# A change to a kernel

A Trainium2 kernel in raw Bass. Each change is traced through the code before it is run; then its result is given, and at the end why.

## The inputs

From the reference program:

~~~python
D_MODEL = 2048
BATCH = 1
SEQ = 256
DEPTH = 2
CHUNK = 64
N_MIXERS = 2
N_LAYERS_A = (DEPTH + 1) // 2
N_LAYERS_B = DEPTH // 2
HEAD_DIM = 64
N_Q_HEADS = D_MODEL // HEAD_DIM
N_KV_HEADS = max(4, N_Q_HEADS // 8)
GQA_GROUP = N_Q_HEADS // N_KV_HEADS
WINDOW = 128
WIN_CHUNKS = WINDOW // CHUNK
QKV_WIDTH = (N_Q_HEADS + 2 * N_KV_HEADS) * HEAD_DIM
SGU_CHUNK = 128
SGU_WIDTH = D_MODEL
SGU_GROUPS = 16
SGU_GROUP_DIM = SGU_WIDTH // SGU_GROUPS
D_FF = -(-8 * D_MODEL // (3 * 256)) * 256
N_MOD = 6
EPS = 1e-6
NEG_INF = -1e30
kernel_name = "hybrid_swa_sink_gmlp_adaln_trunk"
_drawn_inputs = setup_inputs
def setup_inputs(seed: int = 0) -> dict:
    key = jax.random.key(seed)
    ks = jax.random.split(key, 20)
    f32 = jnp.float32
    D = D_MODEL
    T = SGU_CHUNK
    nrm = lambda k, shape, s: jax.random.normal(k, shape, f32) * s
    return {
        "x": nrm(ks[0], (BATCH, SEQ, D), 1.0),
        "c": nrm(ks[1], (BATCH, D), 1.0),
        "w_ada": nrm(ks[2], (DEPTH, D, N_MOD * D), 0.5 * D ** -0.5),
        "b_ada": nrm(ks[3], (DEPTH, N_MOD * D), 0.02),
        "attn_w_qkv": nrm(ks[4], (N_LAYERS_A, D, QKV_WIDTH), D ** -0.5),
        "attn_q_gain": 1.0 + nrm(ks[5], (N_LAYERS_A, HEAD_DIM), 0.05),
        "attn_k_gain": 1.0 + nrm(ks[6], (N_LAYERS_A, HEAD_DIM), 0.05),
        "attn_sinks": nrm(ks[7], (N_LAYERS_A, N_Q_HEADS), 0.5),
        "attn_w_o": nrm(ks[8], (N_LAYERS_A, N_Q_HEADS * HEAD_DIM, D), (N_Q_HEADS * HEAD_DIM) ** -0.5),
        "sgu_w_in": nrm(ks[9], (N_LAYERS_B, D, 2 * SGU_WIDTH), D ** -0.5),
        "sgu_v_gain": 1.0 + nrm(ks[10], (N_LAYERS_B, SGU_WIDTH), 0.05),
        "sgu_w_s": nrm(ks[11], (N_LAYERS_B, SGU_GROUPS, T, T), T ** -0.5),
        "sgu_b_s": 1.0 + nrm(ks[12], (N_LAYERS_B, SGU_GROUPS, T), 0.05),
        "sgu_w_out": nrm(ks[13], (N_LAYERS_B, SGU_WIDTH, D), SGU_WIDTH ** -0.5),
        "ffn_w_gate": nrm(ks[14], (DEPTH, D, D_FF), D ** -0.5),
        "ffn_w_up": nrm(ks[15], (DEPTH, D, D_FF), D ** -0.5),
        "ffn_w_down": nrm(ks[16], (DEPTH, D_FF, D), D_FF ** -0.5),
    }
def setup_inputs(seed=0):
    import zlib
    import numpy as np
    out = dict(_drawn_inputs(seed))
    spreads = {}
    factors = {'attn_q_gain': 8.0,
     'attn_k_gain': 8.0,
     'attn_sinks': 8.0,
     'sgu_v_gain': 6.197,
     'sgu_b_s': 5.385}
    for name, (base, spread) in spreads.items():
        noise = np.random.default_rng([zlib.crc32(name.encode()), seed]).standard_normal(out[name].shape)
        drawn = base * np.exp(spread * noise) if base else spread * noise
        out[name] = __import__('jax').numpy.asarray(drawn.astype(out[name].dtype))
    for name, factor in factors.items():
        out[name] = (out[name] * factor).astype(out[name].dtype)
    return out
~~~

## The kernel

This version passes the check below. Parts that the changes do not touch are left out, as marked.

~~~python
from contextlib import ExitStack
import numpy as np
import concourse.bass as bass
from concourse import mybir
from concourse.alu_op_type import AluOpType as ALU
F32 = mybir.dt.float32
F32R = mybir.dt.float32r
ACT = mybir.ActivationFunctionType
AX = mybir.AxisListType
P = 128
D = 2048
S = 256
DT = D // P
FF = 5632
HEAD = 64
HEADS = D // HEAD
KV_HEADS = 4
PAIRS = HEADS // 2
NWIN = S // HEAD
GROUPS = 16
EPS = 1e-6
NMOD = 6
SH1, SC1, G1, SH2, SC2, G2 = range(NMOD)
RING = 8
KC = 2
NB = 512
BT = NB // P
SPLIT = 4
KI = DT // KC
AHEAD = 4
ADA_BLOCKS = NMOD * D // NB
ADA_PER_VECTOR = D // NB
MOD_COLS = NMOD * D // P
PHASES = [4, 4, 3]
QKV_BLOCKS = (HEADS + 2 * KV_HEADS) * HEAD // NB
OUT_BLOCKS = D // NB
def scores_after(j):
    group, t = divmod(j, PAIRS // KV_HEADS)
    return 8 * (group + 2) + 1 + 2 * t
SCORES_AT = {scores_after(j): j for j in range(PAIRS)}
OUT_AT = {scores_after(j) + 1: j for j in range(PAIRS)}
TURN_AT = {scores_after(j) + 3: j for j in range(PAIRS)}
VALUES_AT = {scores_after(j) + 4: j for j in range(PAIRS)}
STAT_AT = {scores_after(4 * g) - 1: g for g in range(KV_HEADS)}
OUT_ORDER = [(0, 0), (0, 1), (0, 2), (1, 0), (1, 1), (1, 2), (0, 3), (1, 3)]
OUT_DONE = {53: 0, 55: 1, 63: 2, 71: 3}
ATTN_UNITS = ([(b, k) for b in range(QKV_BLOCKS) for k in range(KI)] +
              [(QKV_BLOCKS + b, 2 * k + n) for b, k in OUT_ORDER for n in range(2)] +
              [(QKV_BLOCKS + b, k) for b in (2, 3) for k in range(KI)])
V_TURN_AT = {33 + 7 * k: k for k in range(4)}
MIX_AT = {35 + 7 * k: k for k in range(4)}
PARTED_BLOCKS = 5 * ADA_PER_VECTOR
PRO_ITEMS = 2 * ADA_PER_VECTOR * KI
def weave(units, steps, free=2):
    done = [min(steps, steps * (u + 1) // (units - free)) for u in range(units)]
    return [b - a for a, b in zip([0] + done, done)]
ATTN_RATES = [(4, 2), (21, 3.0), (56, 2.7), (70, 2.6), (72, 0)]
def weave_rates(rates, steps):
    per_unit = []
    for end, rate in rates:
        per_unit += [rate] * (end - len(per_unit))
    total, done, out = sum(per_unit), 0.0, []
    for r in per_unit:
        out.append(int((done + r) * steps / total + 1e-6) - int(done * steps / total + 1e-6))
        done += r
    return out
ATTN_STEPS = weave_rates(ATTN_RATES, 3 * ADA_PER_VECTOR * DT)
BODY_STEPS = [0, 0, 1, 1, 2, 1, 1, 2, 1, 1, 2, 1, 1, 2, 0, 0]
BODY_SUM_AFTER = 11
def ada_parts(q):
    return 2 if q < PARTED_BLOCKS else 1
def ring_order(steps):
    order, taken = [], 0
    for u, n in enumerate(steps):
        order.append(("w", u))
        for _ in range(n):
            if taken % KC == 0:
                order.append(("a", taken // KC))
            taken += 1
    return order
class Stretch:
    def __init__(self, before, units, steps, block_units, repeat=1):
        self.units, self.steps, self.repeat, self.block_units = units, steps, repeat, block_units
        self.order = ring_order(steps)
        self.per_body = len(self.order)
        self.ada_items = sum(steps) // KC
        self.item0, self.unit0, self.block0, self.ada0 = before
        self.end = (self.item0 + self.per_body * repeat, self.unit0 + units * repeat,
                    self.block0 + units // block_units * repeat, self.ada0 + self.ada_items * repeat)
    def place(self, r, i=0):
        return (self.item0 + r) % RING, (self.item0 + r) // RING + 1 + (self.per_body // RING) * i
    def places(self, kind, i=0):
        return {n: self.place(r, i) for r, (k, n) in enumerate(self.order) if k == kind}
    def sums_after(self):
        done, found = 0, {}
        for u, n in enumerate(self.steps):
            for _ in range(n):
                done += 1
                if done % DT == 0:
                    found[max(u - 2, 0)] = done // DT - 1
        return found
def plan():
    attn = Stretch((PRO_ITEMS, 0, 0, PRO_ITEMS), 72, ATTN_STEPS, 8)
    at = attn.end
    ffns = []
    for layer in range(2):
        if layer:
            sgu = Stretch(at, 96, weave(96, 128), 8)
            at = sgu.end
        phases = []
        for ph, blocks in enumerate(PHASES):
            woven = layer == 0 or ph == 0
            up = Stretch(at, 16, BODY_STEPS if woven else [0] * 16, 8, blocks)
            n = 8 * blocks
            down = Stretch(up.end, n, weave(n, ([32, 32, 16] if layer == 0 else [0] * 3)[ph], (2, 2, 8)[ph]), 2 * blocks)
            at = down.end
            phases.append((up, down))
        ffns.append(phases)
    return attn, ffns[0], sgu, ffns[1]
ATTN, FFN0, SGU, FFN1 = plan()
FFN = [FFN0, FFN1]
SUMS_BY = [PRO_ITEMS // KI + sum(at <= u for at in ATTN.sums_after()) for u in range(ATTN.units)]
A_COUNT = [PAIRS, PAIRS + sum(PHASES) + 4]
A_SGU = PAIRS + sum(PHASES)
OUT_TURNS = [FFN1[2][1].block_units * (b + 1) + 2 for b in range(4)]
NORM_BLOCKS = [0, 4, 7, 14]
V_BLOCKS = 10
HT = 2
HP = DT // HT
def trunk(nc, x_in, c_in, w_ada, b_ada, w_qkv, q_gain, k_gain, sinks, w_o, w_in, v_gain, w_s, b_s, w_out,
          w_gate, w_up, w_down, const_tiles, const_slopes, out):
    ctx = ExitStack()
    with ctx:
        def sb(name, shape, dt=F32):
            return ctx.enter_context(nc.sbuf_tensor(name, shape, dt))
        def sem(name):
            return ctx.enter_context(nc.semaphore(name))
        x = sb("x", [P, DT, S])
        h_hi = sb("h_hi", [P, DT, S], F32R)
        h_lo = sb("h_lo", [P, DT, S], F32R)
        a_hi = sb("a_hi", [P, DT, S], F32R)
        a_lo = sb("a_lo", [P, DT, S], F32R)
        ring = [sb(f"ring{s}", [P, KC, NB]) for s in range(RING)]
        w_hi = [sb(f"w_hi{s}", [P, KC, NB], F32R) for s in range(SPLIT)]
        w_lo = [sb(f"w_lo{s}", [P, KC, NB], F32R) for s in range(SPLIT)]
        ada = sb("ada", [P, 2, 2, NB])
        consts = sb("consts", [P, 5, P])
        ident, ones, head_ones, dist, mask = (consts[:, i, :] for i in range(5))
        slopes = sb("slopes", [P, PAIRS])
        sinkt = sb("sinkt", [P, PAIRS])
        mod = sb("mod", [P, 2 * MOD_COLS])
        bias_t = sb("bias_t", [P, 2 * MOD_COLS])
        c_act = sb("c_act", [P, DT])
        vgain = sb("vgain", [P, DT])
        gains = sb("gains", [P, 2])
        kgain = sb("kgain", [P, 1])
        epst = sb("epst", [P, 1])
        root = sb("root", [P, S])
        rstd = sb("rstd", [P, S])
        small = sb("small", [P, 80])
        qrstd, qroot, smax, den, inv = (small[:, a:b] for a, b in ((0, 16), (16, 32), (32, 36), (36, 40), (40, 44)))
        negmax, expsum, sinkexp = ([small[:, a + 4 * i:a + 4 * i + 4] for i in range(2)] for a in (44, 52, 60))
        vroot, vrstd = small[:, 68:70], small[:, 70:72]
        sink_row = sb("sink_row", [1, HEADS])
        work = sb("work", [P, 10752])
        def area(start, *shape):
            n = int(np.prod(shape))
            v = work[:, start:start + n]
            if len(shape) == 2:
                v = v.rearrange("p (a b) -> p a b", a=shape[0])
            if len(shape) == 3:
                v = v.rearrange("p (a b c) -> p a b c", a=shape[0], b=shape[1])
            return v
        x_tok = area(0, 2, D)
        rows = area(4096, 4, P)
        sq = area(4608, BT, S)
        parts = area(5632, BT, S)
        xr = [area(6656, BT, S), area(7680, BT, S)]
        xr_piece = [area(6656 + HT * S * i, HT, S) for i in range(4)]
        hf_piece = [area(8704 + HT * S * i, HT, S) for i in range(4)]
        gate, hid = xr
        x_out = [area(0, 2, NB), area(1024, 2, NB)]
        qbd = area(0, PAIRS // KV_HEADS, NWIN, P)
        kdup = area(2048, KV_HEADS, S)
        vtok = area(3072, NWIN, S)
        pt = [area(4096 + 512 * i, NWIN, P) for i in range(2)]
        sc = [area(5120 + 512 * i, NWIN, P) for i in range(2)]
        pr = [area(6144 + 512 * i, NWIN, P) for i in range(2)]
        qsq = area(7168, BT, S)
        vpad = area(8192, 2, S + HEAD)
        kraw = area(8832, 2, S)
        ksq = area(9344, 2, S)
        abias = [area(9856 + P * i, P) for i in range(2)]
        krstd = area(10112, 512)
        vbuf = area(0, DT, S)
        bs_b = [area(4096, 4, P), area(10240, 4, P)]
        ugate, yf = xr
        ws_raw = [area(8704, 4, P), area(9216, 4, P)]
        ws_t = area(9728, 4, P)
        acc = ctx.enter_context(nc.psum_tensor("acc", [P, 2, BT, S], F32))
        aux = ctx.enter_context(nc.psum_tensor("aux", [P, 4, 512], F32))
        ADA_COLS = aux[:, 3, 0:2 * MOD_COLS]
        TURNED = aux[:, 1, 0:256]
        MIXED = aux[:, 0:2, :].rearrange("p b (t s) -> p (b t) s", t=2)
        VSTAT = aux[:, 2, 0:2]
        QSTAT = aux[:, 3, 2 * MOD_COLS:2 * MOD_COLS + 16]
        consts_loaded = sem("consts_loaded")
        rows_loaded = sem("rows_loaded")
        x_loaded = sem("x_loaded")
        loaded = [sem(f"loaded{s}") for s in range(RING)]
        kdup_loaded = sem("kdup_loaded")
        ws_loaded = [sem("ws_loaded0"), sem("ws_loaded1")]
        out_stored = [sem("out_stored0"), sem("out_stored1")]
        hi_made = sem("hi_made")
        lo_made = sem("lo_made")
        units_done = sem("units_done")
        ada_steps = sem("ada_steps")
        ada_summed = sem("ada_summed")
        mod_made = sem("mod_made")
        acc_read = [sem("acc_read0"), sem("acc_read1")]
        eps_made = sem("eps_made")
        c_made = sem("c_made")
        vecs_loaded = sem("vecs_loaded")
        vecs_copied = sem("vecs_copied")
        bias_made = sem("bias_made")
        rows_turned = sem("rows_turned")
        kgain_made = sem("kgain_made")
        x_turned = sem("x_turned")
        x_copied = sem("x_copied")
        out_turned = sem("out_turned")
        out_copied = sem("out_copied")
        squared = sem("squared")
        x_updated = sem("x_updated")
        tile_squared = sem("tile_squared")
        parts_made = sem("parts_made")
        stat_summed = sem("stat_summed")
        root_made = sem("root_made")
        rstd_made = sem("rstd_made")
        xr_made = sem("xr_made")
        hf_made = sem("hf_made")
        h_hi_made = sem("h_hi_made")
        h_made = sem("h_made")
        att_cleared = sem("att_cleared")
# ... lines 244 to 278 left out
        def mod_col(layer, m, tile):
            return layer * MOD_COLS + m * DT + tile
        def vector_made(layer, m):
            return (layer * NMOD + m + 1) * ADA_PER_VECTOR
        def rows_over(ap, n):
            return ap.unsqueeze(1).to_broadcast([P, n, ap.shape[1]])
        def v_tokens(k):
            return area(BT * S * k, 2, NB)
        @block.sync
        def _(sp):
            def groups_of(w):
                return w.rearrange("(g k p) n -> g p k n", k=KC, p=P)
# ... lines 291 to 293 left out
            def columns(v, b):
                return v[:, :, bass.ds(NB * b, NB)]
            held = [None] * RING
            def send(slot, source, kind, number):
                if held[slot] is not None and held[slot][0] == "w":
                    sp.wait_ge(lo_made, held[slot][1] + 1)
                elif held[slot] is not None:
                    sp.wait_ge(ada_steps, KC * held[slot][1] + KC)
                sp.dma_start(ring[slot][:], source).then_inc(loaded[slot], 16)
                held[slot] = (kind, number)
            def send_body(st, unit_source, i=0):
                q0 = st.ada0 // KI
                for r, (kind, n) in enumerate(st.order):
                    slot = st.place(r)[0]
                    if kind == "w":
                        send(slot, unit_source(n, i), "w", st.unit0 + st.units * i + n)
                    else:
                        layer, b = divmod(q0 + n // KI, ADA_BLOCKS)
                        send(slot, columns(ada_v[layer][n % KI], b + i), "a", st.ada0 + st.ada_items * i + n)
# ... lines 313 to 315 left out
            def attn_unit(n, i):
                b, k = ATTN_UNITS[n]
                if b == 0:
                    return columns(qkv_v[k], QKV_BLOCKS - 1)
                return columns(qkv_v[k], b - 1) if b < QKV_BLOCKS else columns(wo_v[k], b - QKV_BLOCKS)
            def sgu_unit(n, i):
                b, k = divmod(n, KI)
                if b < 2 * OUT_BLOCKS:
                    return columns(win_v[k], (b + OUT_BLOCKS) % (2 * OUT_BLOCKS))
                return columns(wout_v[k], b - 2 * OUT_BLOCKS)
            def send_ffn(layer):
                for ph, (up, down) in enumerate(FFN[layer]):
                    def up_unit(n, i):
                        return columns((gate_v, up_v)[n // KI][layer][n % KI], PHASES[0] * ph + i)
                    def down_unit(n, i):
                        b, k = divmod(n, down.block_units)
                        return columns(down_v[layer][BT // KC * PHASES[0] * ph + k], b)
# ... lines 333 to 371 left out
        def _(act):
# ... lines 373 to 387 left out
            def square_block(n, source):
                if n:
                    act.wait_ge(parts_made, n)
                for sub in (1, 2):
                    if n == NORM_BLOCKS[sub] + 3:
                        act.wait_ge(stat_summed, sub + 1)
                nc.scalar.activation(sq, source, ACT.Square).then_inc(squared, 1)
            def square_x(sub, b):
                square_block(NORM_BLOCKS[sub] + b, x[:, 4 * b:4 * b + 4, :])
# ... lines 397 to 401 left out
            nc.scalar.copy(bias_t[:], TURNED[:, 2 * DT:2 * DT + 2 * MOD_COLS])
            nc.scalar.copy(sinkt[:], TURNED[:, 240:240 + PAIRS]).then_inc(vecs_copied, 1)
            for b in range(4):
                act.wait_ge(x_copied, b + 1)
                square_x(0, b)
            def square_tiles(sub, block):
                act.wait_ge(parts_made, NORM_BLOCKS[sub] + 3)
                for t in range(BT):
                    if t < BT - 1:
                        act.wait_ge(x_updated, (BT - 1) * (sub - 1) + t + 1)
                    else:
                        act.wait_ge(acc_read[block % 2], block // 2 + 1)
                    nc.scalar.activation(sq[:, t, :], x[:, DT - BT + t, :], ACT.Square).then_inc(tile_squared, 1)
            def norm_root(sub):
                act.wait_ge(stat_summed, sub + 1)
                act.wait_ge(eps_made, 1)
                nc.scalar.activation(root[:], aux[:, 2, 0:S], ACT.Sqrt, bias=epst[:], scale=1.0 / D)\
                    .then_inc(root_made, 1)
# ... lines 420 to 433 left out
            def start_norm(sub):
                if sub:
                    norm_root(sub)
                modulate(sub, 0)
                modulate(sub, 1)
            def split_hi(st, u, i=0):
                slot, round_ = st.places("w", i)[u]
                unit = st.unit0 + st.units * i + u
                act.wait_ge(loaded[slot], 16 * round_)
                if st.unit0 + u >= SPLIT:
                    act.wait_ge(units_done, unit + 1 - SPLIT)
                nc.scalar.copy(w_hi[u % SPLIT][:], ring[slot][:]).then_inc(hi_made, 1)
            def split_stretch(st, after_last, after_unit, i=0, norm=None, later=lambda u: None):
                for u in range(st.units):
                    if u == (AHEAD - 1 if st.unit0 else 1):
                        after_last()
                    if u >= AHEAD:
                        after_unit(u - AHEAD)
                    split_hi(st, u, i)
                    if norm is not None and 2 <= u - 1 < HP:
                        modulate(norm, u - 1)
                    if u >= AHEAD:
                        later(u - AHEAD)
            norm_root(0)
            def read_kv():
                act.wait_ge(units_done, 8)
                act.wait_ge(att_cleared, 1)
                nc.scalar.copy(kraw, acc[:, 0, 0:2, :])
                nc.scalar.activation(ksq, acc[:, 0, 0:2, :], ACT.Square)
                nc.scalar.copy(vpad[:, :, HEAD:], acc[:, 0, 2:4, :]).then_inc(acc_read[0], 1)
# ... lines 464 to 476 left out
            def bias_of(j):
                if j >= 2:
                    act.wait_ge(biased, j - 1)
                nc.scalar.activation(abias[j % 2], dist, ACT.Copy, scale=slopes[:, j:j + 1]).then_inc(abias_made, 1)
            def exps(j):
                act.wait_ge(negmax_made, j + 1)
                if j >= 2:
                    act.wait_ge(p_turned, j - 1)
                for n in range(NWIN):
                    k0 = HEAD if n == 0 else 0
                    nc.scalar.activation(pr[j % 2][:, n, k0:], sc[j % 2][:, n, k0:], ACT.Exp,
                                         bias=negmax[j % 2][:, n:n + 1], accum_out=expsum[j % 2][:, n:n + 1])
                nc.scalar.activation(sinkexp[j % 2], negmax[j % 2], ACT.Exp, bias=sinkt[:, j:j + 1])\
                    .then_inc(exp_made, 1)
            def copy_turned(j):
                act.wait_ge(p_turned, j + 1)
                if j >= 2:
                    act.wait_ge(o_summed, j - 1)
                nc.scalar.copy(pt[j % 2], aux[:, 1, :].rearrange("p (n q) -> p n q", n=NWIN)).then_inc(p_copied, 1)
            def o_hi(j):
                act.wait_ge(o_summed, j + 1)
                nc.scalar.copy(a_hi[:, j, :], aux[:, 2, S * (j % 2):S * (j % 2) + S]).then_inc(a_hi_made, 1)
            def after_out(b, block, sub):
                act.wait_ge(acc_read[block % 2], block // 2 + 1)
                square_x(sub, b)
            def attn_after(u):
# ... lines 503 to 522 left out
                if u in TURN_AT:
                    copy_turned(TURN_AT[u])
                if u in VALUES_AT:
                    o_hi(VALUES_AT[u])
                if u in STAT_AT:
                    act.wait_ge(q_summed, STAT_AT[u] + 1)
                    nc.scalar.activation(qroot, QSTAT, ACT.Sqrt, bias=epst[:], scale=1.0 / HEAD)\
                        .then_inc(q_root, 1)
                if u in SCORES_AT:
# ... lines 532 to 534 left out
                    exps(j)
                    if j + 1 < PAIRS:
                        bias_of(j + 1)
            def out_after(u):
                if u in OUT_DONE:
                    after_out(OUT_DONE[u], QKV_BLOCKS + OUT_DONE[u], 1)
            split_stretch(ATTN, lambda: start_norm(0), out_after, norm=0, later=attn_after)
            def ffn(layer, start):
                sub, a0 = 2 * layer + 1, A_COUNT[layer]
                after_last = start
                for ph, (up, down) in enumerate(FFN[layer]):
                    gp, upp = up.block0 % 2, (up.block0 + 1) % 2
                    def after_up(i):
                        act.wait_ge(acc_read[upp], (up.block0 + 1) // 2 + 1 + i)
                        nc.scalar.copy(a_hi[:, bass.ds(4 * i, 4), :], hid).then_inc(a_hi_made, 1)
                    def after_gate(i):
                        act.wait_ge(units_done, up.unit0 + up.units * i + 8)
                        act.wait_ge(acc_read[upp], (up.block0 + 1) // 2 + i)
                        nc.scalar.activation(gate, acc[:, gp], ACT.Silu).then_inc(acc_read[gp], 1)
                    def body(i, after_last, norm):
                        def after_unit(u):
                            if u == 7:
                                after_gate(i)
                        split_stretch(up, after_last, after_unit, i, sub if norm else None)
                    body(0, after_last, ph == 0)
                    with act.Fori(1, up.repeat) as i:
                        body(i, lambda: after_up(i - 1), False)
                    def after_down(u):
                        b, s = divmod(u, down.block_units)
                        if ph == 2 and s == down.block_units - 1 and layer == 0:
                            after_out(b, down.block0 + b, 2)
                        if ph == 2 and layer == 1 and u in OUT_TURNS:
                            store_block(OUT_TURNS.index(u))
                    split_stretch(down, lambda: after_up(up.repeat - 1), after_down)
                    after_last = lambda: None
            def store_block(b):
                act.wait_ge(out_turned, b + 1)
                if b >= 2:
                    act.wait_ge(out_stored[b % 2], 16)
                nc.scalar.copy(x_out[b % 2], aux[:, 0:2, :]).then_inc(out_copied, 1)
            def next_norm(sub, last_block):
                def f():
                    square_tiles(sub, last_block)
                    start_norm(sub)
                return f
# ... lines 580 to 615 left out
        def _(dve):
            def reduce_block(n, b, read_by, times):
                dve.wait_ge(squared, n + 1)
                if times:
                    dve.wait_ge(read_by, times)
                nc.vector.tensor_reduce(out=parts[:, b, :], in_=sq.rearrange("p t s -> p s t"), axis=AX.X,
                                        op=ALU.add).then_inc(parts_made, 1)
            def reduce_x(sub, b):
                reduce_block(NORM_BLOCKS[sub] + b, b, *((vstat_summed, 1) if sub == 3 else (stat_summed, sub)))
            def ada_step(q, s, slot, round_, looped, after_loop, i=0):
                parts_n = ada_parts(q)
                into = ada[:, 0 if looped else q % 2, s % parts_n, :]
                if s % KC == 0:
                    dve.wait_ge(loaded[slot], 16 * round_)
                weight, scale = ring[slot][:, s % KC, :], c_act[:, s:s + 1]
                if s < parts_n:
                    if looped or after_loop or q >= 2:
                        dve.wait_ge(ada_summed, q + i - (0 if looped or after_loop else 1))
                    nc.vector.tensor_scalar(into, weight, scale, None, ALU.mult).then_inc(ada_steps, 1)
                else:
                    dve.wait_ge(ada_steps, DT * (q + i) + s - parts_n + 1)
                    nc.vector.scalar_tensor_tensor(out=into, in0=weight, scalar=scale, in1=into,
                                                   op0=ALU.mult, op1=ALU.add).then_inc(ada_steps, 1)
            def make_mod(q, i=0):
                cols = bass.ds(BT * q + BT * i, BT)
                dve.wait_ge(ada_summed, q + i + 1)
                nc.vector.tensor_tensor(mod[:, cols], ADA_COLS[:, cols], bias_t[:, cols], ALU.add)\
                    .then_inc(mod_made, 1)
            def update_x(layer, m, b, block, end_unit, by_tile=False):
                g = mod_col(layer, m, 4 * b)
                dve.wait_ge(units_done, end_unit)
                dve.wait_ge(mod_made, vector_made(layer, m))
                for t in range(BT):
                    xt = x[:, 4 * b + t, :]
                    last = nc.vector.scalar_tensor_tensor(out=xt, in0=acc[:, block % 2, t, :],
                                                          scalar=mod[:, g + t:g + t + 1], in1=xt,
                                                          op0=ALU.mult, op1=ALU.add)
                    if by_tile and t < BT - 1:
                        last.then_inc(x_updated, 1)
                last.then_inc(acc_read[block % 2], 1)
            def norm_x(sub, k):
                n = HP * sub + k
                if k == 0:
                    dve.wait_ge(root_made, sub + 1)
                    nc.vector.reciprocal(rstd[:], root[:]).then_inc(rstd_made, 1)
                    dve.wait_ge(rstd_made, sub + 1)
                if k >= 4:
                    dve.wait_ge(hf_made, n - 3)
                nc.vector.tensor_tensor(xr_piece[k % 4], x[:, HT * k:HT * k + HT, :], rows_over(rstd[:], HT), ALU.mult)\
                    .then_inc(xr_made, 1)
            def h_lo_of(sub, k):
                dve.wait_ge(h_hi_made, HP * sub + k + 1)
                nc.vector.tensor_tensor(h_lo[:, HT * k:HT * k + HT, :], hf_piece[k % 4],
                                        h_hi[:, HT * k:HT * k + HT, :].bitcast(F32), ALU.subtract).then_inc(h_made, 1)
            def start_norm(sub):
                if sub:
                    norm_x(sub, 0)
                    norm_x(sub, 1)
                h_lo_of(sub, 0)
                if sub:
                    norm_x(sub, 2)
                h_lo_of(sub, 1)
            def start_first():
                make_mod(PRO_ITEMS // KI - 1)
                start_norm(0)
            def split_lo(st, u, i=0):
                slot = st.places("w")[u][0]
                dve.wait_ge(hi_made, st.unit0 + st.units * i + u + 1)
                nc.vector.tensor_tensor(w_lo[u % SPLIT][:], ring[slot][:], w_hi[u % SPLIT][:].bitcast(F32),
                                        ALU.subtract).then_inc(lo_made, 1)
            def split_stretch(st, after_last, after_unit, i=0, looped=False, after_loop=False,
                              norm=None, later=lambda u: None):
                step, sums = 0, st.sums_after()
                if looped:
                    sums = {BODY_SUM_AFTER: 0} if st.ada_items else {}
                for u in range(st.units):
                    if u == (AHEAD - 1 if st.unit0 else 1):
                        after_last()
                    if u >= AHEAD:
# ... lines 695 to 727 left out
            def norm_k():
                dve.wait_ge(vecs_loaded, 16 * 9)
                nc.vector.scalar_tensor_tensor(out=kgain[:], in0=gains[:, 0:1], scalar=HEAD ** -0.5,
                                               in1=gains[:, 1:2], op0=ALU.mult, op1=ALU.mult).then_inc(kgain_made, 1)
                dve.wait_ge(k_root, 1)
                nc.vector.reciprocal(krstd, krstd).then_inc(k_recip, 1)
                dve.wait_ge(k_recip, 1)
                dve.wait_ge(kgain_made, 1)
                kf = kraw.rearrange("p m s -> p (m s)")
                nc.vector.scalar_tensor_tensor(out=kf, in0=kf, scalar=kgain[:], in1=krstd,
                                               op0=ALU.mult, op1=ALU.mult).then_inc(k_normed, 1)
            def softmax_in(j):
                t, n_pairs = j % 4, PAIRS // KV_HEADS
                dve.wait_ge(scored, j + 1)
                dve.wait_ge(abias_made, j + 1)
                if j >= 2:
                    dve.wait_ge(exp_made, j - 1)
                for n in range(NWIN):
                    k0 = HEAD if n == 0 else 0
                    last = nc.vector.scalar_tensor_tensor(
                        out=sc[j % 2][:, n, k0:], in0=aux[:, 0, P * n + k0:P * n + P],
# ... lines 749 to 756 left out
            def softmax_out(j):
                dve.wait_ge(exp_made, j + 1)
                nc.vector.tensor_tensor(den, expsum[j % 2], sinkexp[j % 2], ALU.add).then_inc(den_made, 1)
                dve.wait_ge(den_made, j + 1)
                nc.vector.reciprocal(inv, den).then_inc(inv_made, 1)
                dve.wait_ge(inv_made, j + 1)
                nc.vector.tensor_tensor(pr[j % 2], pr[j % 2], inv.unsqueeze(2).to_broadcast([P, NWIN, P]), ALU.mult)\
                    .then_inc(probs_made, 1)
            def o_lo(j):
                dve.wait_ge(a_hi_made, j + 1)
                nc.vector.tensor_tensor(a_lo[:, j, :], aux[:, 2, S * (j % 2):S * (j % 2) + S],
                                        a_hi[:, j, :].bitcast(F32), ALU.subtract).then_inc(a_made, 1)
            def after_out(layer, m, b, block, end_unit, sub):
                last_block = b == OUT_BLOCKS - 1
                update_x(layer, m, b, block, end_unit, last_block)
                if not last_block:
                    reduce_x(sub, b)
            def attn_after(u):
# ... lines 775 to 782 left out
                if u in SCORES_AT:
                    dve.wait_ge(q_recip, SCORES_AT[u] // 4 + 1)
                    softmax_in(SCORES_AT[u])
                if u in VALUES_AT:
                    o_lo(VALUES_AT[u])
            def out_after(u):
                if u in OUT_DONE:
                    after_out(0, G1, OUT_DONE[u], QKV_BLOCKS + OUT_DONE[u], u + 1, 1)
            split_stretch(ATTN, start_first, out_after, norm=0, later=attn_after)
            def ffn(layer, start):
# ... lines 793 to 795 left out
                for ph, (up, down) in enumerate(FFN[layer]):
                    gp, upp = up.block0 % 2, (up.block0 + 1) % 2
                    def multiply_up(i):
                        dve.wait_ge(units_done, up.unit0 + up.units * (i + 1))
                        dve.wait_ge(acc_read[gp], up.block0 // 2 + 1 + i)
                        nc.vector.tensor_tensor(hid, acc[:, upp], gate, ALU.mult).then_inc(acc_read[upp], 1)
                    def hidden_lo(i):
                        dve.wait_ge(a_hi_made, a0 + done + i + 1)
                        nc.vector.tensor_tensor(a_lo[:, bass.ds(4 * i, 4), :], hid,
                                                a_hi[:, bass.ds(4 * i, 4), :].bitcast(F32), ALU.subtract)\
                            .then_inc(a_made, 1)
                    def body(i, after_last, norm, previous=None):
                        def after_unit(u):
                            if u == 0 and previous is not None:
                                hidden_lo(previous)
                        split_stretch(up, after_last, after_unit, i, looped=True, norm=sub if norm else None)
                    body(0, after_last, ph == 0)
                    with dve.Fori(1, up.repeat) as i:
                        body(i, lambda: multiply_up(i - 1), False, i - 1)
                    def after_block(b, down=down, ph=ph):
                        end = down.unit0 + down.block_units * (b + 1)
                        if ph == 2 and layer == 0:
                            after_out(layer, G2, b, down.block0 + b, end, 2)
                        else:
                            update_x(layer, G2, b, down.block0 + b, end)
                    def after_down(u):
                        if u == 0:
                            hidden_lo(up.repeat - 1)
                        if (u + 1) % down.block_units == 0:
                            after_block(u // down.block_units)
# ... lines 826 to 830 left out
            def next_norm(sub, last):
                def f():
                    last()
                    start_norm(sub)
                return f
# ... lines 836 to 880 left out
        def _(pe):
# ... lines 882 to 896 left out
            def wait_sums_free(block, i=0):
                if block < 2:
                    pe.wait_ge(x_copied, 4)
                else:
                    pe.wait_ge(acc_read[block % 2], block // 2 + i)
            def ada_sum(q, looped, i=0, stats=0):
                sums, parts_n = ada[:, 0 if looped else q % 2], ada_parts(q)
                pe.wait_ge(ada_steps, DT * (q + i + 1))
                if looped or q:
# ... lines 906 to 914 left out
            def norm_stat(sub):
                by_tile = sub > 0
                blocks = 3 if by_tile else 4
                pe.wait_ge(parts_made, NORM_BLOCKS[sub] + blocks)
                for b in range(blocks):
                    done = nc.tensor.matmul(aux[:, 2, 0:S], ones, parts[:, b, :], start=b == 0, stop=b == 3)
                if by_tile:
                    for t in range(BT):
                        pe.wait_ge(tile_squared, BT * (sub - 1) + t + 1)
                        done = nc.tensor.matmul(aux[:, 2, 0:S], ones, sq[:, t, :], start=False, stop=t == BT - 1)
                done.then_inc(stat_summed, 1)
            def stay_warm(block, count):
                wait_sums_free(block)
                for n in range(count):
                    nc.tensor.matmul(acc[:, block % 2, 0, 0:P], ones, ones, start=True, stop=True,
                                     skip_group_check=True)
# ... lines 931 to 948 left out
            for half in range(2):
                done = nc.tensor.matmul(TURNED[HEAD * half:HEAD * half + HEAD, 240:240 + PAIRS], ones[0:1, 0:HEAD],
                                        sink_row[0:1, half:HEADS:2], start=True, stop=True)
            done.then_inc(rows_turned, 1)
# ... lines 953 to 956 left out
            def turn_v(r):
                if r:
                    pe.wait_ge(v_copied, r)
                for n in range(2):
                    for m in range(2):
                        key0 = HEAD * (2 * r + n)
                        done = nc.tensor.transpose(aux[:, 1, S * n + P * m:S * n + P * m + P],
                                                   vpad[:, m, key0:key0 + P], ident)
                done.then_inc(v_turned, 1)
            def q_stat(g, u):
                pe.wait_ge(q_squared, g + 1)
                pe.wait_ge(mod_made, SUMS_BY[u])
                for t in range(4):
                    for n in range(NWIN):
                        for half in range(2):
                            done = nc.tensor.matmul(QSTAT[HEAD * half:HEAD * half + HEAD, NWIN * t + n:NWIN * t + n + 1],
                                                    qsq[:, t, HEAD * n:HEAD * n + HEAD],
                                                    head_ones[:, HEAD * half:HEAD * half + 1], start=True, stop=True,
                                                    skip_group_check=True)
                done.then_inc(q_summed, 1)
            def scores(j):
# ... lines 978 to 983 left out
                for n in range(NWIN):
                    k0 = HEAD if n == 0 else 0
                    done = nc.tensor.matmul(aux[:, 0, P * n + k0:P * n + P], qbd[:, t, n, :],
                                            kdup[:, g, HEAD * (n - 1) + k0:HEAD * (n + 1)], start=True, stop=True,
                                            skip_group_check=True)
                done.then_inc(scored, 1)
            def turn_p(j):
                pe.wait_ge(probs_made, j + 1)
                if j:
                    pe.wait_ge(p_copied, j)
                for n in range(NWIN):
                    done = nc.tensor.transpose(aux[:, 1, P * n:P * n + P], pr[j % 2][:, n, :], ident)
                done.then_inc(p_turned, 1)
# ... lines 997 to 1009 left out
            def attn_after(u):
# ... lines 1011 to 1015 left out
                if b == 1 and s in (2, 3):
                    turn_v(s - 2)
                if u in VALUES_AT:
                    values(VALUES_AT[u])
                if u in STAT_AT:
                    q_stat(STAT_AT[u], u)
# ... lines 1022 to 1025 left out
            def run(st, activations, after_unit, i=0, looped=False, order=None):
                sums = st.sums_after() if not looped else {}
                for u in range(st.units):
                    b, v = divmod(u, st.block_units)
# ... lines 1030 to 1038 left out
                    if u in sums:
                        stats = sum(at < u for at in STAT_AT) if st is ATTN else 0
                        ada_sum(st.ada0 // KI + sums[u], False, stats=stats)
                    if looped and st.ada_items and u == BODY_SUM_AFTER:
                        ada_sum(st.ada0 // KI, True, i)
                    after_unit(u)
            def use_h(sub, first):
                wait = (lambda v: pe.wait_ge(h_made, HP * sub + v + 1)) if first else None
                return h_hi, h_lo, wait
            def use_a(count, per_group, first):
                wait = (lambda v: pe.wait_ge(a_made, count + per_group * (v // 2 + 1))) if first else None
                return a_hi, a_lo, wait
            stay_warm(0, 12)
            run(ATTN, lambda b: use_h(0, b == 0) if b < QKV_BLOCKS else use_a(0, 4, b == QKV_BLOCKS), attn_after,
                order=ATTN_UNITS)
            def ffn(layer):
# ... lines 1055 to 1061 left out
                    def after_down(u):
                        if layer == 1 and ph == 2 and u in OUT_TURNS:
                            turn_out(OUT_TURNS.index(u))
                    run(down, lambda b: use_a(a0, 1, b == 0), after_down)
                    a0 += up.repeat
            def turn_out(b):
                block = FFN1[2][1].block0 + b
                pe.wait_ge(acc_read[block % 2], block // 2 + 1)
                if b:
                    pe.wait_ge(out_copied, b)
                for n in range(2):
                    for t in range(4):
                        done = nc.tensor.transpose(aux[:, n, P * t:P * t + P], x[:, 4 * b + t, P * n:P * n + P], ident)
                done.then_inc(out_turned, 1)
            ffn(0)
            def sgu_after(u):
# ... lines 1078 to 1084 left out
                if u in V_TURN_AT:
                    k = V_TURN_AT[u]
                    pe.wait_ge(ws_loaded[k % 2], 32 * (k // 2 + 1))
                    if k:
                        pe.wait_ge(ws_masked, k)
                    else:
                        pe.wait_ge(vroot_made, 1)
                    for t in range(4):
# ... lines 1093 to 1111 left out
            stay_warm(SGU.block0, 24)
            run(SGU, lambda b: use_h(2, b == 0) if b < 2 * OUT_BLOCKS else use_a(A_SGU, 1, b == 2 * OUT_BLOCKS),
                sgu_after)
            ffn(1)
# ... lines 1116 to 1118 left out
def constant_tiles():
    i = np.arange(P)
    half = i // HEAD
    tiles = np.zeros((P, 5, P), np.float32)
    tiles[:, 0] = np.eye(P)
    tiles[:, 1] = 1
    tiles[:, 2] = half[:, None] == half[None, :]
    tiles[:, 3] = np.abs(i[:, None] % HEAD + HEAD - i[None, :])
    tiles[:, 4] = half[None, :] >= half[:, None]
    return tiles
def constant_slopes():
    slope = -(2.0 ** (-8.0 * np.arange(1, HEADS + 1) / HEADS)).astype(np.float32)
    return np.ascontiguousarray(np.repeat(slope.reshape(PAIRS, 2).T, HEAD, axis=0))
INPUTS = ["x", "c", "w_ada", "b_ada", "attn_w_qkv", "attn_q_gain", "attn_k_gain", "attn_sinks", "attn_w_o",
          "sgu_w_in", "sgu_v_gain", "sgu_w_s", "sgu_b_s", "sgu_w_out", "ffn_w_gate", "ffn_w_up", "ffn_w_down"]
def kernel(**inputs):
    import concourse.bacc as bacc
    from concourse.bass_utils import run_bass_kernel_spmd
    nc = bacc.Bacc("TRN2", target_bir_lowering=False, num_devices=1)
    arrays = {f"in_{name}": np.ascontiguousarray(inputs[name]) for name in INPUTS}
    arrays["const_tiles"] = constant_tiles()
    arrays["const_slopes"] = constant_slopes()
    args = [nc.dram_tensor(name, a.shape, F32, kind="ExternalInput").ap() for name, a in arrays.items()]
    result = nc.dram_tensor("out", (1, S, D), F32, kind="ExternalOutput").ap()
    trunk(nc, *args, result)
    r = run_bass_kernel_spmd(nc, [arrays], core_ids=[0])
    return r.results[0]["out"]
~~~

## The check

Each version is built for the chip and then run in the instruction-level simulator with its race detector on. The run must end, and the outputs must be finite and agree with the reference within bounds. A version can fail by a data race, a semaphore race, a deadlock, NaN or inf, wrong values, a read of memory that it has not written, or a refusal by the build. The simulator fills memory that was never written with NaN and refuses most reads of bytes that still belong to an earlier tile.

## Change 1, to the kernel above

~~~diff
--- before.py
+++ after.py
@@ -40,7 +40,7 @@
 SCORES_AT = {scores_after(j): j for j in range(PAIRS)}
 OUT_AT = {scores_after(j) + 1: j for j in range(PAIRS)}
 TURN_AT = {scores_after(j) + 3: j for j in range(PAIRS)}
-VALUES_AT = {scores_after(j) + 4: j for j in range(PAIRS)}
+VALUES_AT = {min(scores_after(j) + 5, 51): j for j in range(PAIRS)}
 STAT_AT = {scores_after(4 * g) - 1: g for g in range(KV_HEADS)}
 OUT_ORDER = [(0, 0), (0, 1), (0, 2), (1, 0), (1, 1), (1, 2), (0, 3), (1, 3)]
 OUT_DONE = {53: 0, 55: 1, 63: 2, 71: 3}
~~~

### Trace

1. The diff has one hunk. The key of `VALUES_AT` changes from `scores_after(j) + 4` to `min(scores_after(j) + 5, 51)`. Three engines use the map: PE (`values`), ACT (`o_hi`) and DVE (`o_lo`). Touched: `pt`, PSUM bank `aux[:, 2]`, `a_hi`, `a_lo`, and semaphores `o_summed`, `a_hi_made`, `a_made`. No shape or allocation changes.

2. Do any keys collide and drop a pair? `scores_after(j)` is `8 * (group + 2) + 1 + 2 * t`: 17 for j=0, 23 for j=3, 31 for j=7, 39 for j=11, 45 for j=14, 47 for j=15. The old keys were 21, 23, ..., 51. The new keys are 22, 24, ..., 50 for j=0..14, and min(52, 51)=51 for j=15. There are sixteen distinct keys, so no pair is lost.

3. The new keys are even, so they meet `TURN_AT` of the next pair. At u=22, `TURN_AT` gives j=1 and `VALUES_AT` gives j=0. ACT runs `copy_turned(1)`, which has no `o_summed` wait because j<2, and then `o_hi(0)`. At u=24 ACT runs `copy_turned(2)`, which waits `o_summed` >= 1; `values(0)` supplies that at u=22. The reuse of `pt[0]` is therefore still covered by `act.wait_ge(o_summed, j - 1)`. The head of `values` is left out, so its own waits are not judged.

4. u=24 is also in `STAT_AT` (16, 24, 32, 40). PE prints `values` before `q_stat`; ACT prints `o_hi` before the `q_summed` wait. Those two orders agree. DVE's statistics lines are left out. On the printed lines nothing circular appears here.

5. At the end, j=14 is at u=50 and j=15 at u=51, now one unit apart. They use different halves of `aux[:, 2]` through `S * (j % 2)`. Whether `values(15)` waits for the reads of j=14 stands in left-out lines, and this is left undecided.

6. Who consumes the products? `use_a(0, 4, b == QKV_BLOCKS)` gives `pe.wait_ge(a_made, count + per_group * (v // 2 + 1))`, so v=0,1 need 4, v=2,3 need 8, v=4,5 need 12 and v=6,7 need 16. `QKV_BLOCKS` is (32 + 8) * 64 / 512 = 5, so units 0..39 are QKV. `ATTN_UNITS` then follows `OUT_ORDER`: units 40,41 are (5, 0..1), 42,43 are (5, 2..3), 44,45 are (5, 4..5), 46..51 belong to block 6, and 52,53 are (5, 6..7).

7. Are the counts available in time? `run` calls `after_unit(u)` at the end of the loop body for u, so `values` at key u is issued on PE behind the matmuls of unit u.
   - Unit 40 needs `a_made` 4, so `values(3)`: key 28, before it.
   - Unit 42 needs 8, so `values(7)`: key 36, before it.
   - Unit 44 needs 12, so `values(11)`: the old key was 43, one unit earlier. The new key is min(44, 51) = 44, behind unit 44 itself.
   - Unit 52 needs 16, so `values(15)`: key 51, before it. The cap of 51 protects this unit only.

8. Can `a_made` reach 12 by another route? During attention its printed increment is in `o_lo(j)`, once per pair, and `A_COUNT[0]` is `PAIRS`, which fits 16 in all. `o_lo(11)` waits `a_hi_made` >= 12, `o_hi(11)` waits `o_summed` >= 12, and that count belongs to `values(11)`. By key 43 only `values(0)` to `values(10)` have been issued (j=10 at key 42), so `a_made` stops at 11.

9. Does the part of `run` left out change this? Its lines 1030 to 1038 hold the unit's waits and matmuls. Whether v comes from `ATTN_UNITS[44]` or from `divmod(44, 8)`, the result is b=5, v=4, and the wait value is 12. `after_unit(u)` is printed below those lines. The Trainium skill's overview page says that each engine has its own instruction stream and that engines synchronize only through semaphores, so PE cannot pass its own blocked wait to reach `values(11)`.

10. The other engines cannot free it. ACT reaches `later(44)` after `split_hi` of unit 48, which waits `units_done` >= 45, and unit 44 never finishes. Even past that, `o_hi(11)` would need `values(11)`. The cycle is PE unit 44 → `a_made` 12 → `o_lo(11)` → `o_hi(11)` → `values(11)` → PE after unit 44.

11. Weighing: the bank question of step 5 is only possible and lies later, at u=51. The cycle at unit 44 holds on every schedule and is met first. The forecast is that the version stops there, with PE waiting for ever on `a_made`.

Verdict before the run: it deadlocks (chance of passing: 3 in 100).

### Result

The version deadlocked.

~~~text
DeadlockException: Deadlock detected!
simulate(): machine quiescent with 13 timeline(s) still parked — deadlock:
  Core 0: DVE waits for ACT, ACT waits for PE, PE waits for DVE.
  The program has branches, so an instruction said to be still to come may never run.
  Core 0: DVE is stuck at I-6435 (TensorTensor, kernel.py:684): hi_made (Sem116) is 48 and must be >= 49. ACT I-3091 (TensorCopy, kernel.py:445) would add 1, but ACT is stuck at it; 487 more instructions would add to it.
  Core 0: ACT is stuck at I-3091 (TensorCopy, kernel.py:445): units_done (Sem118) is 44 and must be >= 45. PE I-11333 (Matmult, kernel.py:894) would add 1, but comes 24 instructions after I-11309, where PE is stuck; 491 more instructions would add
~~~

## Trying a fix

Steps 7 to 10 found this. DVE lacks hi_made 49, ACT needs units_done 45, and PE, stuck at I-11309, has completed 44 units: unit 44 needs a_made 12, from values(11) behind it. Only pair 11 needs key 43; the other delays can stay.

~~~diff
--- before.py
+++ after.py
@@ -41,5 +41,5 @@
 OUT_AT = {scores_after(j) + 1: j for j in range(PAIRS)}
 TURN_AT = {scores_after(j) + 3: j for j in range(PAIRS)}
-VALUES_AT = {min(scores_after(j) + 5, 51): j for j in range(PAIRS)}
+VALUES_AT = {min(scores_after(j) + 5, 43 if j < 12 else 51): j for j in range(PAIRS)}
 STAT_AT = {scores_after(4 * g) - 1: g for g in range(KV_HEADS)}
 OUT_ORDER = [(0, 0), (0, 1), (0, 2), (1, 0), (1, 1), (1, 2), (0, 3), (1, 3)]
~~~

Pair 11 returns to key 43, so values(11), o_hi(11) and o_lo(11) can run before unit 44 needs a_made 12. The sixteen keys stay distinct, with 42 and 43 now adjacent. Pairs 12 to 15 keep 46, 48, 50 and 51, ahead of unit 52. The remaining risk is the reuse of the halves of aux[:, 2] near 51, whose waits likely stand in left-out lines; pairs 0 to 10 already got through with the later keys. Chance of passing: 87 in 100.

The patched version passed the check.

The run confirms the cycle at unit 44 and its cure: the patched version passed in the simulator, though it was not run on a chip. The printed message says that PE waits for DVE, and breaks off before it names PE's semaphore; that it is `a_made` rests on the code and on this patch, which changes the key of pair 11 alone. Pair 11 gives up its delay, since key 43 is its old key; pair 15 already had its old key 51 through the cap. The remark on reuse of the halves of `aux[:, 2]` rests on left-out lines, and the pass shows only that no fault was raised there.

## Why change 1 failed

Where a product that an engine waits for depends, directly or through other engines, on work that the same engine issues, that work has to be issued before the wait. In this code an item at key `u` is issued behind unit `u`, because `after_unit(u)` stands at the end of the body. The Trainium skill's page "Trainium Architecture — The Big Picture" gives each engine its own instruction stream, so no other engine can issue the item in PE's place. Before the change, key 43 put `values(11)` one unit ahead of its consumer. On a chip the same waits would hang (not run).

The trace in hindsight. Steps 6 to 8 decided it, and they hold: the needs are 4, 8, 12 and 16 at units 40, 42, 44 and 52, and the cap of 51 guarded only the last. Step 10's stop of ACT is what the message prints.

Step 5 rested on left-out lines about pairs 14 and 15. The patched version has the same keys 50 and 51 for them, so the simulator raises no fault there; that settles nothing about the chip. Steps 3, 4 and 9 also met left-out lines, and step 9 closed its own by taking two ways of forming v that agree. Step 3 says too broadly that the new keys are even: by step 2 the key of pair 15 is 51, which is odd. Nothing in the forecast turned on that.

To carry over. When a step woven into an engine's stream is moved to a later unit, list for each item the wait on that engine that needs its product, directly or through other engines, and check that the item is issued before that wait, at every group boundary and not only the last.
